# A change to a kernel

A Trainium2 kernel in Tile. Each change is traced through the code before it is run; then its result is given, and at the end why.

## The inputs

From the reference program:

~~~python
D_MODEL = 1024
BATCH = 1
SEQ = 512
DEPTH = 2
N_MIXERS = 4
EPS = 1e-6
D_FF = 2816
REL_BUCKETS = 32
REL_MAX_DIST = 2048
REL_HEADS = 8
A_HEADS = 8
A_HEAD_DIM = D_MODEL // A_HEADS
IDX_HEADS = 8
IDX_DIM = 64
TOPK_MAX = 256
Q_BLOCK = 128
A_SPLITS = (D_MODEL, 2 * D_MODEL, 3 * D_MODEL,
            3 * D_MODEL + IDX_HEADS * IDX_DIM,
            3 * D_MODEL + IDX_HEADS * IDX_DIM + IDX_DIM)
A_IN = 3 * D_MODEL + IDX_HEADS * IDX_DIM + IDX_DIM + IDX_HEADS
B_CHUNK = 128
B_HALF = 3 * D_MODEL
B_GROUPS = 8
C_KERNEL = 31
D_PAIRS = ((128, 1), (512, 4), (2048, 16))
D_NGROUPS = len(D_PAIRS)
D_HEADS = 8
D_HEAD_DIM = 64
D_BLOCK = 128
D_SPAN = D_BLOCK * max(dil for _, dil in D_PAIRS)
D_IN = 3 * D_NGROUPS * D_HEADS * D_HEAD_DIM
D_OUT = D_HEADS * D_HEAD_DIM
kernel_name = "hybrid_interleaved_dsa_gmlp_conv_dilated"
_drawn_inputs = setup_inputs
def setup_inputs(seed: int = 0) -> dict:
    key = jax.random.key(seed)
    ks = jax.random.split(key, 32)
    nrm = lambda k, shape, s: jax.random.normal(k, shape, jnp.float32) * s
    nA, nB, nC, nD = n_uses(0), n_uses(1), n_uses(2), n_uses(3)
    D = D_MODEL
    return {
        "x": nrm(ks[0], (BATCH, SEQ, D), 1.0),
        "norm_g": 1.0 + nrm(ks[1], (DEPTH, 3, D), 0.05),
        "final_g": 1.0 + nrm(ks[2], (D,), 0.05),
        "ffn_w_in": nrm(ks[3], (DEPTH, 2, D, 2 * D_FF), D ** -0.5),
        "ffn_w_out": nrm(ks[4], (DEPTH, 2, D_FF, D), D_FF ** -0.5),
        "rel_table": nrm(ks[5], (REL_BUCKETS, REL_HEADS), 0.5),
        "a_w_in": nrm(ks[6], (nA, D, A_IN), D ** -0.5),
        "a_w_out": nrm(ks[7], (nA, D, D), D ** -0.5),
        "b_w_in": nrm(ks[8], (nB, D, 2 * B_HALF), D ** -0.5),
        "b_b_in": nrm(ks[9], (nB, 2 * B_HALF), 0.02),
        "b_ln_g": 1.0 + nrm(ks[10], (nB, B_HALF), 0.05),
        "b_ln_b": nrm(ks[11], (nB, B_HALF), 0.02),
        "b_w_sp": nrm(ks[12], (nB, B_GROUPS, B_CHUNK, B_CHUNK), B_CHUNK ** -0.5),
        "b_b_sp": 1.0 + nrm(ks[13], (nB, B_GROUPS, B_CHUNK), 0.05),
        "b_w_out": nrm(ks[14], (nB, B_HALF, D), B_HALF ** -0.5),
        "c_w_pw1": nrm(ks[15], (nC, D, 2 * D), D ** -0.5),
        "c_b_pw1": nrm(ks[16], (nC, 2 * D), 0.02),
        "c_w_dw": nrm(ks[17], (nC, C_KERNEL, D), C_KERNEL ** -0.5),
        "c_b_dw": nrm(ks[18], (nC, D), 0.02),
        "c_ln_g": 1.0 + nrm(ks[19], (nC, D), 0.05),
        "c_ln_b": nrm(ks[20], (nC, D), 0.02),
        "c_w_pw2": nrm(ks[21], (nC, D, D), D ** -0.5),
        "c_b_pw2": nrm(ks[22], (nC, D), 0.02),
        "d_w_in": nrm(ks[23], (nD, D, D_IN), D ** -0.5),
        "d_w_out": nrm(ks[24], (nD, D_OUT, D), D_OUT ** -0.5),
    }
def setup_inputs(seed=0):
    import zlib
    import numpy as np
    out = dict(_drawn_inputs(seed))
    spreads = {}
    factors = {'b_b_in': 3.843, 'b_ln_g': 3.371, 'b_ln_b': 8.0, 'b_b_sp': 3.186}
    for name, (base, spread) in spreads.items():
        noise = np.random.default_rng([zlib.crc32(name.encode()), seed]).standard_normal(out[name].shape)
        drawn = base * np.exp(spread * noise) if base else spread * noise
        out[name] = __import__('jax').numpy.asarray(drawn.astype(out[name].dtype))
    for name, factor in factors.items():
        out[name] = (out[name] * factor).astype(out[name].dtype)
    return out
~~~

## The kernel

This version passes the check below. Parts that the changes do not touch are left out, as marked.

~~~python
import itertools
import math
from contextlib import ExitStack
import numpy as np
import concourse.bass as bass
import concourse.tile as tile
from concourse import mybir
from concourse.masks import make_identity
from concourse._compat import with_exitstack
F32 = mybir.dt.float32
F32R = mybir.dt.float32r
I32 = mybir.dt.int32
AF = mybir.ActivationFunctionType
ALU = mybir.AluOpType
PSUM = bass.MemoryType.PSUM
P = 128
D = 1024
S = 512
KD = D // P
NT = S // P
DFF = 2816
EPS = 1e-6
HEADS = 8
IDX_HEADS = 8
IDX_DIM = 64
TOPK = 128
BUCKETS = 32
MAX_DIST = 2048
BH = 3072
NBH = BH // P
GROUPS = 8
GT = NBH // GROUPS
MAGIC = float(0x5F3759DF)
NOT_CAUSAL = -3.0e38
TAKEN = -3.3e38
MASKED = -3.0e38
LOAD = 8
HALF = S // 2
CHUNKS = (3, 4, 3)
FFN_PLAN = "PPPP" + "SSS" + "P" * 8 + "SSSS" + "P" * 8 + "SSS" + "P" * 6
PLAN = FFN_PLAN + "P" * 37 + FFN_PLAN + FFN_PLAN + "P" * 72 + FFN_PLAN + "P" * 6
N_LOADS = sum(4 if k == "S" else 1 for k in PLAN)
N_PIECES = N_LOADS * LOAD
TBW = 640
class WeightStream:
    RINGS = {"raw": 4, "r22": 1, "w": 3, "x": 2}
    FORMS = 7
    def __init__(self, nc, pool, dram):
        self.nc, self.pool, self.dram = nc, pool, dram
        self.spool = None
        self.specs = []
        self.loads, self.units = [], []
        for kind in PLAN:
            base, n = len(self.units), len(self.loads)
            if kind == "P":
                self.loads.append(("raw", base))
                self.units.append(("P", n, 0))
            else:
                self.loads += [("raw", base + 4), ("raw", base + 4), ("r22", base + 6), ("raw", base + 5)]
                self.units += [("F", n, f) for f in range(self.FORMS)]
        self.used = {r: [] for r in self.RINGS}
        self.raw, self.conv = {}, {}
        self.sum = None
        self.loaded = self.converted = 0
        self.current, self.at = -1, LOAD
        self.half_done = False
        self.background = []
        self.pops = 1
        self.lo_engine = nc.vector
    def _free(self, ring, below):
        used, n = self.used[ring], self.RINGS[ring]
        return len(used) < n or used[-n] < below
    def _load_to(self, n, between=None):
        while self.loaded < min(n, N_LOADS):
            i = self.loaded
            ring, last = self.loads[i]
            if not self._free(ring, self.converted) or (ring == "r22" and self.spool is None):
                return
            if ring == "r22":
                t = self.spool.tile([P, LOAD * P], F32, tag="r22", bufs=1, name=f"raw{i}")
            else:
                t = self.pool.tile([P, LOAD * P], F32, tag="raw", bufs=4, name=f"raw{i}")
            self.used[ring].append(last)
            if between is None:
                self.nc.sync.dma_start(t, self.dram[i])
            else:
                half = LOAD // 2 * P
                self.nc.sync.dma_start(t[:, :half], self.dram[i, :, :half])
                between()
                self.nc.sync.dma_start(t[:, half:], self.dram[i, :, half:])
            self.raw[i] = t
            self.loaded += 1
    def _parts(self, u, ring):
        pool = self.pool if ring == "w" else self.spool
        hi = pool.tile([P, LOAD * P], F32R, tag=ring + "hi", bufs=self.RINGS[ring], name=f"whi{u}")
        lo = pool.tile([P, LOAD * P], F32R, tag=ring + "lo", bufs=self.RINGS[ring], name=f"wlo{u}")
        self.used[ring].append(u)
        self.conv[u] = (hi, lo)
        return hi, lo
    def _split(self, src, hi, lo, s=slice(0, LOAD * P)):
        self.nc.scalar.activation(hi[:, s], src[:, s], AF.Copy)
        self.lo_engine.tensor_tensor(lo[:, s], src[:, s], hi[:, s].bitcast(F32), op=ALU.subtract)
    def start(self, between):
        self._load_to(1, between)
    def first_half(self):
        hi, lo = self._parts(0, "w")
        self._split(self.raw[0], hi, lo, slice(0, LOAD // 2 * P))
        self.converted = 1
    def _source(self, i, f):
        r11, r21, r22, r12 = (self.raw.get(i + j) for j in range(4))
        tt = self.nc.vector.tensor_tensor
        if f == 0:
            return r11
        if f == 1:
            self.sum = self.spool.tile([P, LOAD * P], F32, tag="wsum", bufs=1, name=f"wsum{i}")
            tt(self.sum, r21, r22, op=ALU.add)
            return self.sum
        if f == 2:
            tt(self.sum, self.sum, r11, op=ALU.subtract)
            return self.sum
        if f == 3:
            return r12
        if f == 4:
            tt(r21, r11, r21, op=ALU.subtract)
            return r21
        if f == 5:
            tt(r12, r12, self.sum, op=ALU.subtract)
            return r12
        return r22
    def _convert_to(self, n):
        while self.converted < min(n, len(self.units)):
            u = self.converted
            kind, i, f = self.units[u]
            if kind == "F" and self.spool is None:
                break
            self._load_to(self.loaded + 4)
            rings = [r for r in ("w", "x")[:1 if kind == "P" else 2] if self._free(r, self.current)]
            if not rings:
                break
            src = self.raw[i] if kind == "P" else self._source(i, f)
            hi, lo = self._parts(u, rings[0])
            if kind == "P" and u < 3:
                for h in range(2):
                    self._split(src, hi, lo, slice(h * LOAD // 2 * P, (h + 1) * LOAD // 2 * P))
            else:
                self._split(src, hi, lo)
            self.conv.pop(u - 8, None)
            self.raw.pop(i - 8, None)
            self.converted += 1
            self._load_to(self.loaded + 4)
            if kind == "P":
                for _ in range(min(2 * self.pops, len(self.background))):
                    self.background.pop(0)()
    def _next(self):
        self.current += 1
        u = self.current
        if u:
            self._convert_to(u + 1 + min(4, u + 1))
        assert self.converted > u
        return u
    def take(self, *specs):
        if self.at == LOAD:
            u, self.at = self._next(), 0
            assert self.units[u][0] == "P"
        if self.current == 0 and self.at == LOAD // 2:
            self._split(self.raw[0], *self.conv[0], slice(LOAD // 2 * P, LOAD * P))
            self._convert_to(2)
        s = slice(self.at * P, (self.at + len(specs)) * P)
        self.at += len(specs)
        assert self.at <= LOAD
        self.specs += specs
        hi, lo = self.conv[self.current]
        return hi[:, s], lo[:, s]
    def form(self, f, specs):
        assert self.at == LOAD
        u = self._next()
        assert self.units[u][0] == "F" and self.units[u][2] == f
        if f == 0:
            self.specs += specs
        return self.conv[u]
    def background_until(self, done):
        while not done():
            self.background.pop(0)()
@with_exitstack
def tile_trunk(ctx: ExitStack, tc, specs_out, xT, wst, gT, rel, onehot, bu, bv, lng, lnb, wspT, bsp, out):
    nc = tc.nc
    const = ctx.enter_context(tc.tile_pool(name="const", bufs=1))
    wpool = ctx.enter_context(tc.tile_pool(name="wpool", bufs=1))
    small = ctx.enter_context(tc.tile_pool(name="small", bufs=1))
    psum = ctx.enter_context(tc.tile_pool(name="psum", bufs=1, space=PSUM))
    dram = ctx.enter_context(tc.tile_pool(name="dram", bufs=1, space=bass.MemoryType.DRAM))
    ctx.enter_context(tc.manual_schedule())
    counter = [0]
    def uname(s):
        counter[0] += 1
        return f"{s}_{counter[0]}"
    def pad(pool, size):
        pool.tile([P, size // 4], F32, name=uname("pad"))
    W = WeightStream(nc, wpool, wst)
    mm = nc.tensor.matmul
    def bank(tag="acc"):
        return psum.tile([P, 512], F32, tag=tag, bufs=4, name=uname(tag))
    H = [const.tile([P, S], F32, name=f"h{j}") for j in range(KD)]
    pad(const, 480)
    XH = [const.tile([P, S], F32R, name=f"xh{j}") for j in range(KD)]
    XL = [const.tile([P, S], F32R, name=f"xl{j}") for j in range(KD)]
    pad(const, 32)
    pad(small, 32)
    g_sb = const.tile([P, 7, KD], F32, name="g_sb")
# ... lines 210 to 215 left out
    ident = const.tile([P, P], F32, name="ident")
    make_identity(nc, ident)
    ones = const.tile([P, P], F32, name="ones")
    nc.vector.memset(ones, 1.0)
    ones_r = const.tile([P, P], F32R, name="ones_r")
    nc.scalar.activation(ones_r, ones, AF.Copy)
    def rsqrt(v, shape):
        i = small.tile(shape, I32, tag=f"s0_{shape[1]}", bufs=1, name=uname("nwi"))
        t = small.tile(shape, F32, tag=f"s1_{shape[1]}", bufs=1, name=uname("nwt"))
        y = small.tile(shape, F32, tag=f"nwy{shape[1]}", bufs=1, name=uname("nwy"))
        nc.vector.tensor_scalar(i, v.bitcast(I32), 1, None, op0=ALU.logical_shift_right)
        nc.vector.tensor_scalar(y.bitcast(I32), i, -1.0, MAGIC, op0=ALU.mult, op1=ALU.add)
        for _ in range(3):
            nc.vector.tensor_tensor(t, y, y, op=ALU.mult)
            nc.vector.scalar_tensor_tensor(t, t, -0.5, v, op0=ALU.mult, op1=ALU.mult)
            nc.vector.scalar_tensor_tensor(y, t, 1.5, y, op0=ALU.add, op1=ALU.mult)
        return y
    acc = [None]
    def weigh(j, norm):
        g = g_sb[:, norm, j:j + 1]
        nc.scalar.activation(XH[j], H[j], AF.Copy, scale=g)
        nc.vector.scalar_tensor_tensor(XL[j], H[j], g, XH[j].bitcast(F32), op0=ALU.mult, op1=ALU.subtract)
    def square(j, s=slice(0, S), adder=nc.vector):
        if j == 0:
            if s.start == 0:
                acc[0] = small.tile([P, S], F32, tag="acc", bufs=1, name=uname("sqacc"))
            nc.scalar.activation(acc[0][:, s], H[j][:, s], AF.Square)
        else:
            sq = small.tile([P, S], F32, tag="s0_512", bufs=1, name=uname("sq"))
            nc.scalar.activation(sq[:, s], H[j][:, s], AF.Square)
            adder.tensor_tensor(acc[0][:, s], acc[0][:, s], sq[:, s], op=ALU.add)
    def prepare(j, norm):
        weigh(j, norm)
        square(j)
    def token_scale(tag="aux"):
        ah = small.tile([P, S], F32R, tag="s0_512", bufs=1, name=uname("ah"))
        al = small.tile([P, S], F32R, tag="s1_512", bufs=1, name=uname("al"))
        nc.scalar.activation(ah, acc[0], AF.Copy)
        nc.vector.tensor_tensor(al, acc[0], ah.bitcast(F32), op=ALU.subtract)
        ps = bank(tag)
        mm(ps, ones_r, ah, start=True, stop=False)
        mm(ps, ones_r, al, start=False, stop=True)
        v = small.tile([P, S], F32, tag="ms", bufs=1, name=uname("ms"))
        nc.vector.tensor_scalar(v, ps, 1.0 / D, EPS, op0=ALU.mult, op1=ALU.add)
        return rsqrt(v, [P, S])
    def as_columns(rb):
        ps = bank("aux")
        for t in range(NT):
            nc.tensor.transpose(ps[:, t * P:(t + 1) * P], rb[:, t * P:(t + 1) * P], ident)
        c = small.tile([P, NT], F32, tag="rcol", bufs=1, name=uname("rcol"))
        nc.vector.tensor_copy(c, ps.rearrange("p (t q) -> p t q", q=P)[:, :, 0])
        return c
    def mul3(ps, w, x, first, last, **kw):
        (wh, wl), (xh, xl) = w, x
        mm(ps, wh, xh, start=first, stop=False, **kw)
        mm(ps, wh, xl, start=False, stop=False, **kw)
        mm(ps, wl, xh, start=False, stop=last, **kw)
    def x_parts(k):
        return XH[k], XL[k]
    def group(banks, cols, K, spec, parts=x_parts, hooks={}, stop=True):
        for k in range(K):
            for ps, c in zip(banks, cols):
                mul3(ps, W.take(spec(k, c)), parts(k), k == 0, stop and k == K - 1)
            if k in hooks:
                hooks[k]()
        if K in hooks:
            hooks[K]()
    def single(ps, c, K, spec, parts=x_parts):
        for k in range(K):
            mul3(ps, W.take(spec(k, c)), parts(k), k == 0, k == K - 1)
    def split(src, hi, lo):
        nc.scalar.activation(hi, src, AF.Copy)
        nc.vector.tensor_tensor(lo, src, hi.bitcast(F32), op=ALU.subtract)
    def scale_columns(ps):
        for t in range(NT):
            mm(ps[:, t:t + 1], acc[0][:, t * P:(t + 1) * P], ones[:, :1], start=True, stop=True)
        v = small.tile([P, NT], F32, tag="vcol", bufs=1, name=uname("vcol"))
        nc.vector.tensor_scalar(v, ps[:, :NT], 1.0 / D, EPS, op0=ALU.mult, op1=ALU.add)
        return rsqrt(v, [P, NT])
    def scale_rows(rc, ps):
        for t in range(NT):
            mm(ps[:, t * P:(t + 1) * P], rc[:, t:t + 1].broadcast_to([P, P]), ident, start=True, stop=True)
        rb = small.tile([P, S], F32, tag="nwy512", bufs=1, name=uname("rb"))
        rh = small.tile([P, S], F32, tag="ms", bufs=1, name=uname("rh"))
        nc.scalar.activation(rb, ps, AF.Copy)
        nc.scalar.activation(rh, ps, AF.Copy, scale=0.5)
        return rb, rh
    def ffn(layer, which, norm, finish, begin=None, hooks=None, parts=1):
        NJ = DFF // P
        KP = KD // 2
        n1, n2 = slice(0, HALF), slice(HALF, S)
        with tc.tile_pool(name=uname("ffn"), bufs=1) as fp:
            W.spool = fp
            pad(fp, 352 if begin else 448)
            TH = [fp.tile([P, 4, HALF], F32R, name=uname("th")) for _ in range(KP)]
            TL = [fp.tile([P, 4, HALF], F32R, name=uname("tl")) for _ in range(KP)]
            def gate_tile():
                return fp.tile([P, 2, S], F32, tag="gate", bufs=2, name=uname("gate"))
            def y_tiles():
                return (fp.tile([P, 2, S], F32R, tag="yh", bufs=4, name=uname("yh")),
                        fp.tile([P, 2, S], F32R, tag="yl", bufs=4, name=uname("yl")))
# ... lines 317 to 320 left out
            def sums(kp):
                xg, t = gate_tile(), gate_tile()
                for i in range(2):
                    k = 2 * kp + i
                    nc.scalar.activation(xg[:, i], H[k], AF.Copy, scale=g_sb[:, norm, k:k + 1])
                tt = nc.gpsimd.tensor_tensor
                tt(t[:, 0, n1], xg[:, 0, n2], xg[:, 0, n1], op=ALU.subtract)
                tt(t[:, 0, n2], xg[:, 1, n2], xg[:, 0, n2], op=ALU.subtract)
                tt(t[:, 1, n1], xg[:, 1, n2], t[:, 0, n1], op=ALU.subtract)
                tt(t[:, 1, n2], xg[:, 1, n1], t[:, 1, n1], op=ALU.subtract)
                split(t.rearrange("p a b -> p (a b)"), TH[kp].rearrange("p a b -> p (a b)"),
                      TL[kp].rearrange("p a b -> p (a b)"))
            def right(f, kp):
                if f in (0, 3, 5):
                    k, s = ((2 * kp, n1), (2 * kp + 1, n1), (2 * kp + 1, n2))[(0, 3, 5).index(f)]
                    return XH[k][:, s], XL[k][:, s]
                i = {1: 0, 4: 1, 2: 2, 6: 3}[f]
                return TH[kp][:, i], TL[kp][:, i]
            def spec_in(k, c):
                return ("ffn_w_in", (layer, which), k * P, [(0, c * P, P)])
            def spec_pairs(pair):
                return [spec_in(2 * kp + odd, col + pair + p)
                        for odd, col in ((0, 0), (0, NJ), (1, NJ), (1, 0)) for p in range(2) for kp in range(KP)]
            R, Y, later = {}, [], []
            def as_y(g):
                yh, yl = y_tiles()
                flat = "p a b -> p (a b)"
                nc.scalar.activation(yh.rearrange(flat), g.rearrange(flat), AF.Copy)
                later.append(lambda: nc.vector.tensor_tensor(yl.rearrange(flat), g.rearrange(flat),
                                                             yh.rearrange(flat).bitcast(F32), op=ALU.subtract))
                Y.append((yh, yl))
            def step():
                for _ in range(min(1, len(later))):
                    later.pop(0)()
            def flush():
                while later:
                    later.pop(0)()
            def plain_pairs(banks, g):
                for i in range(2):
                    nc.vector.tensor_tensor(g[:, i], banks[2 * i], R["b"], op=ALU.mult)
                nc.scalar.activation(g, g, AF.Silu)
                def up():
                    for i in range(2):
                        nc.vector.tensor_tensor(g[:, i], g[:, i], banks[2 * i + 1], op=ALU.mult)
                later.append(up)
                later.append(lambda: as_y(g))
            def two_pairs(pair, tag, between=()):
                A, B, C = bank(tag), bank(tag), bank(tag)
                g = gate_tile()
                specs = spec_pairs(pair)
                copies = {}
                def product(f, ps, first, last):
                    wh, wl = W.form(f, specs)
                    for p in range(2):
                        for kp in range(KP):
                            s = slice((p * KP + kp) * P, (p * KP + kp + 1) * P)
                            mul3(ps[:, p * HALF:(p + 1) * HALF], (wh[:, s], wl[:, s]), right(f, kp),
                                 first and kp == 0 and p == 0, last and kp == KP - 1, skip_group_check=True)
                def copy(name, ps):
                    copies[name] = fp.tile([P, S], F32, tag=name, bufs=1, name=uname(name))
                    nc.scalar.activation(copies[name], ps, AF.Copy)
                def halves(x):
                    return x.rearrange("p (q n) -> p q n", n=HALF)
                between = list(between)
                def tick():
                    if between:
                        between.pop(0)()
                    step()
                product(0, A, True, True)
                copy("m1", A)
                tick()
                product(1, C, True, True)
                copy("m5", C)
                tick()
                product(2, A, False, True)
                copy("u2", A)
                tick()
                product(3, B, True, True)
                nc.vector.tensor_tensor(g[:, :, n1], halves(B), halves(copies["m1"]), op=ALU.add)
                tick()
                product(4, A, False, True)
                copy("u3", A)
                nc.gpsimd.tensor_tensor(copies["u3"], copies["u3"], copies["m5"], op=ALU.add)
                tick()
                product(5, C, False, True)
                nc.vector.tensor_tensor(g[:, :, n2], halves(C), halves(copies["u2"]), op=ALU.add)
                nc.gpsimd.tensor_tensor(g, g, R["b"].unsqueeze(1).broadcast_to([P, 2, S]), op=ALU.mult)
                tick()
                product(6, A, False, True)
                flush()
                def up():
                    nc.vector.tensor_tensor(g[:, :, n1], g[:, :, n1], halves(A), op=ALU.mult)
                    nc.vector.tensor_tensor(g[:, :, n2], g[:, :, n2], halves(copies["u3"]), op=ALU.mult)
                later.append(lambda: nc.scalar.activation(g, g, AF.Silu))
                later.append(up)
                later.append(lambda: as_y(g))
            def scale():
                R["ps"] = R.get("ps") or bank("aux")
                R["c"] = scale_columns(R["ps"])
            def spread():
                R["b"], R["h"] = scale_rows(R["c"], R["ps"])
            banks = [bank() for _ in range(4)]
            group(banks, [0, NJ, 1, NJ + 1], KD, spec_in,
                  hooks={k: lambda k=k: (hooks[k]() if hooks else None, k == 3 and not hooks and scale(),
                                         k == 5 and not hooks and spread(), k % 2 and sums(k // 2))
                         for k in range(KD)})
            g0 = gate_tile()
            if hooks:
                R["ps"] = bank("aux")
            done, n_dp = 0, 0
            for ci, dps in enumerate(CHUNKS):
                p0, Y[:] = done, []
                done += 2 * dps
                if ci == 0:
                    done += 2
                for i in range(dps):
                    pair = 2 + 2 * n_dp
                    between = ()
                    if n_dp == 0:
                        between = [scale, spread, lambda: plain_pairs(banks, g0)]
                        between = between if hooks else between[2:]
                    two_pairs(pair, "acc" if n_dp % 2 else "aux", between)
# ... lines 443 to 445 left out
                tag0 = "acc" if n_dp % 2 else "aux"
                tag1 = "aux" if n_dp % 2 else "acc"
                def spec_out(k, c, p0=p0):
                    return ("ffn_w_out", (layer, which), (p0 + k) * P, [(0, c * P, P)])
                end = ci == len(CHUNKS) - 1
# ... lines 451 to 453 left out
                for at in range(0, S, n):
                    s = slice(at, at + n)
                    def y_parts(k):
                        return Y[k // 2][0][:, k % 2, s], Y[k // 2][1][:, k % 2, s]
                    def add(j, ps):
                        t = gate_tile()[:, 0]
                        nc.vector.tensor_tensor(t[:, s], ps[:, s], R["h"][:, s], op=ALU.mult)
                        nc.vector.tensor_tensor(H[j][:, s], H[j][:, s], t[:, s], op=ALU.add)
                        if end:
                            finish(j, s)
# ... lines 464 to 471 left out
    def load_table(oh_sb):
        rel_sb = bp.tile([BUCKETS, HEADS], F32, name="rel_sb")
        nc.gpsimd.dma_start(rel_sb, rel)
        nc.gpsimd.dma_start(oh_sb, onehot)
        return rel_sb, oh_sb
    def bias_rows(rel_sb, oh_sb, oh):
        rows = bp.tile([HEADS, TBW], F32, name="rows")
        rh = bp.tile([BUCKETS, HEADS], F32R, name="rh")
        rl = bp.tile([BUCKETS, HEADS], F32R, name="rl")
        nc.scalar.activation(oh, oh_sb, AF.Copy)
        split(rel_sb, rh, rl)
        for s in (slice(0, TBW // 2), slice(TBW // 2, TBW)):
            ps = bank("aux")
            mm(ps[:HEADS, :TBW // 2], rh, oh[:, s], start=True, stop=False)
            mm(ps[:HEADS, :TBW // 2], rl, oh[:, s], start=False, stop=True)
            nc.vector.tensor_copy(rows[:, s], ps[:HEADS, :TBW // 2])
        d = dram.tile([HEADS, P, TBW], F32, name="dist")
        nc.gpsimd.dma_start(d, rows.unsqueeze(1).broadcast_to([HEADS, P, TBW]))
        return d
    def mixer_a(dist, next_norm):
# ... lines 492 to 494 left out
        def spec_a(k, c):
            if c == "kw":
                return ("a_w_in", (0,), k * P, [(0, KI0, IDX_DIM), (IDX_DIM, WI0, IDX_HEADS)])
            return ("a_w_in", (0,), k * P, [(0, c, P)])
        with ExitStack() as stack:
            ap = stack.enter_context(tc.tile_pool(name="mixa", bufs=1))
            V = [ap.tile([P, D], F32, name=f"v{t}") for t in range(NT)]
            score = {b: ap.tile([P, (b + 1) * P], F32, name=f"score{b}") for b in range(1, NT)}
            pad(ap, 352)
            rq = ap.tile([P, NT], F32, name="rq")
            caus = ap.tile([P, P], F32, name="caus")
# ... lines 506 to 509 left out
            R = {}
            def scale():
                R["b"] = token_scale("acc")
            kw = bank()
# ... lines 514 to 516 left out
            QK = {}
            def projections(heads, tag):
                for h in heads:
                    for which in range(2):
# ... lines 521 to 524 left out
                        t = ap.tile([P, S], F32, tag="qk", bufs=12, name=uname("qk"))
# ... lines 526 to 530 left out
            def max8(b, m):
                m[0] = ap.tile([P, 8], F32, tag="m8", bufs=4, name=uname("m8"))
                nc.vector.max(m[0], score[b])
            def replace8(b, m):
                nc.vector.match_replace(out=score[b], in_to_replace=m[0], in_values=score[b], imm_value=TAKEN)
            def to_mask(b):
                nc.vector.tensor_scalar(score[b], score[b], (TAKEN + NOT_CAUSAL) / 2, MASKED,
                                        op0=ALU.is_gt, op1=ALU.mult)
                mask[b] = score[b]
            def top_k(b):
                m = [None]
                return [lambda: max8(b, m), lambda: replace8(b, m)] * (TOPK // 8) + [lambda: to_mask(b)]
            def interleave(a, b):
                pairs = [f for ab in zip(a, b) for f in ab]
                n = min(len(a), len(b))
                return pairs + a[n:] + b[n:]
            with tc.tile_pool(name="mixai", bufs=1) as ip:
                ki = ip.tile([P, S], F32, name="ki")
                kh = ip.tile([P, S], F32R, name="kh")
                kl = ip.tile([P, S], F32R, name="kl")
                wiT = ip.tile([IDX_DIM + IDX_HEADS, S], F32, name="wiT")
                wi = ip.tile([P, NT, IDX_HEADS], F32, name="wi")
# ... lines 553 to 560 left out
                for h in range(IDX_HEADS):
                    a, b = (lo, hi) if h % 2 == 0 else (hi, lo)
                    t = ip.tile([P, S], F32R, name=f"qs{h}")
# ... lines 564 to 581 left out
                def score_one(b, h):
# ... lines 583 to 588 left out
                    rl = ip.tile([P, S], F32, tag="rl", bufs=3, name=uname("rl"))
# ... lines 590 to 619 left out
            vp = stack.enter_context(tc.tile_pool(name="mixav", bufs=1))
            pad(vp, 352)
            O = {}
            first = []
            def spec_o(k, c):
                return ("a_w_out", (0,), k * P, [(0, c * P, P)])
            def out_first():
                first.extend(bank() for _ in range(4))
                for k in range(HEADS - 1):
                    while k not in O:
                        yield
                    for j in range(3):
                        mul3(first[j], W.take(spec_o(k, j)), O[k], k == 0, False)
                        yield
            fill = itertools.chain(projections(range(4, HEADS), "acc"), out_first())
            def filler(n):
                for _ in range(n):
                    next(fill, None)
            prob, tb, turned = {}, {}, {}
            def load_bias(h):
                t = vp.tile([P, S], F32, tag="tb", bufs=3, name=uname("tb"))
                nc.gpsimd.dma_start(t, bass.AP(tensor=dist.tensor, offset=dist.offset + h * P * TBW + P - 1,
                                               ap=[[TBW - 1, P], [1, S]]))
                tb[h] = t
            def logits(h, b):
# ... lines 645 to 647 left out
                lg = vp.tile([P, S], F32, tag="lg", bufs=2, name=uname("lg"))
                pr = vp.tile([P, S], F32, tag="pr", bufs=5, name=uname("pr"))
                st = vp.tile([P, 4], F32, tag="st", bufs=5, name=uname("st"))
# ... lines 651 to 658 left out
            def normalize(h, b):
                n = (b + 1) * P
                pr, st = prob[h, b]
                nc.vector.reciprocal(st[:, 3:4], st[:, 2:3])
                nc.vector.tensor_scalar(pr[:, :n], pr[:, :n], st[:, 3:4], None, op0=ALU.mult)
            def turn(h, b):
                n = (b + 1) * P
                pr, _ = prob.pop((h, b))
                ps = bank("aux")
                for j in range(b + 1):
                    nc.tensor.transpose(ps[:, j * P:(j + 1) * P], pr[:, j * P:(j + 1) * P], ident)
                pT = vp.tile([P, S], F32, tag="pT", bufs=2, name=uname("pT"))
                nc.scalar.activation(pT[:, :n], ps[:, :n], AF.Copy)
                turned[h, b] = pT
            po = [None]
            def values(h, b):
                if b == 0:
                    po[0] = first[3] if first else bank()
                pT = turned.pop((h, b))
                for j in range(b + 1):
                    mm(po[0][:, b * P:(b + 1) * P], V[j][:, h * P:(h + 1) * P], pT[:, j * P:(j + 1) * P],
                       start=j == 0, stop=j == b)
                if b == NT - 1:
                    oh = vp.tile([P, S], F32R, name=f"oh{h}")
                    ol = vp.tile([P, S], F32R, name=f"ol{h}")
                    split(po[0], oh, ol)
                    O[h] = (oh, ol)
# ... lines 686 to 707 left out
            def finish(j, ps):
                nc.vector.tensor_tensor(H[j], ps, H[j], op=ALU.add)
                prepare(j, next_norm)
# ... lines 711 to 723 left out
    def mixer_b(next_norm):
        with tc.tile_pool(name="mixb", bufs=1) as bp:
            V = [bp.tile([P, BH], F32, name=f"bv{t}") for t in range(NT)]
            wT = bp.tile([P, GROUPS, P], F32, name="wT")
            wsum = bp.tile([P, GROUPS, P], F32, name="wsum")
            bs = bp.tile([P, GROUPS, P], F32, name="bs")
            bu_sb = bp.tile([P, NBH], F32, name="bu_sb")
            lng_sb = bp.tile([P, NBH], F32, name="lng_sb")
            lnb_sb = bp.tile([P, NBH], F32, name="lnb_sb")
            stats = bp.tile([P, NT, 6, 6], F32, name="stats")
            mv = bp.tile([P, NT, 2], F32, name="mv")
            ve = bp.tile([P, NT], F32, name="ve")
            pad(bp, 96)
            R = {}
            with tc.tile_pool(name="mixbv", bufs=1) as vp:
                bias = vp.tile([P, BH], F32, name="bias")
# ... lines 740 to 748 left out
                for c in range(6):
# ... lines 750 to 769 left out
                    for t in range(NT):
                        z = vp.tile([P, 512], F32, tag="z", bufs=2, name=uname("z"))
# ... lines 772 to 782 left out
            def normalize(c, t):
                v = V[t][:, c * 512:(c + 1) * 512]
                nc.vector.tensor_scalar(v, v, mv[:, t, 0:1], rs[:, t:t + 1], op0=ALU.subtract, op1=ALU.mult)
                normed[0] += 1
            W.background += [lambda c=c, t=t: normalize(c, t) for c in range(6) for t in range(NT)]
            CH = 8
            with tc.tile_pool(name="mixbu", bufs=1) as up:
                Y = {}
                def u_part(d):
                    ps = bank("acc")
                    single(ps, d, KD, lambda k, c: ("b_w_in", (0,), k * P, [(0, c * P, P)]))
                    u = up.tile([P, S], F32, tag="u", bufs=3, name=uname("u"))
                    nc.vector.tensor_tensor(u, ps, rb, op=ALU.mult)
                    nc.scalar.activation(u, u, AF.Gelu_apprx_tanh, bias=bu_sb[:, d:d + 1])
                    return u
                def gated(d, u):
# ... lines 799 to 803 left out
                    t1 = up.tile([P, P], F32, tag="t1", bufs=2, name=uname("t1"))
                    nc.vector.scalar_tensor_tensor(t1, wsum[:, g, :], lnb_sb[:, d:d + 1], bs[:, g, :],
                                                   op0=ALU.mult, op1=ALU.add)
                    y = up.tile([P, NT, P], F32, tag="y", bufs=1, name=uname("y"))
# ... lines 808 to 812 left out
                    yh = up.tile([P, S], F32R, tag="byh", bufs=CH + 1, name=uname("byh"))
                    yl = up.tile([P, S], F32R, tag="byl", bufs=CH + 1, name=uname("byl"))
# ... lines 815 to 819 left out
                    def spec(k, c):
                        return ("b_w_out", (0,), (d0 + k) * P, [(0, c * P, P)])
# ... lines 822 to 839 left out
                out_part(NBH // CH - 1)
    def into(norm):
        return lambda j, s: prepare(j, norm)
    def behind(k):
        if k + 1 < KD:
            weigh(k + 1, 0)
        square(k, adder=nc.gpsimd)
        if k == 3:
            dist.append(bias_rows(*table))
    W.first_half()
    weigh(0, 0)
    with tc.tile_pool(name="bias", bufs=1) as bp:
        table, dist = [], []
        def begin(spare):
            oh, oh_sb = (t.rearrange("p a b -> p (a b)")[:BUCKETS, :TBW] for t in spare)
            table.extend(load_table(oh_sb.bitcast(F32)))
            table.append(oh)
# ... lines 857 to 864 left out
    def finish(j, s):
        if j < KD - 1:
            square(j, s)
        else:
            if not sq:
                sq.append(small.tile([P, S], F32, tag="s1_512", bufs=1, name="last_sq"))
            nc.scalar.activation(sq[0][:, s], H[j][:, s], AF.Square)
        nc.scalar.activation(H[j][:, s], H[j][:, s], AF.Copy, scale=g_sb[:, 6, j:j + 1])
        if s.start and j in (4, 5):
            (norm_scale if j == 4 else norm_rest)(slice(0, s.start), False)
    R = {}
    def norm_scale(s, end):
        sums = [bank("aux") for _ in range(nt)]
        for part in (acc[0], sq[0]):
            for t in range(nt):
                at = s.start + t * P
                mm(sums[t][:, :1], part[:, at:at + P], ones[:, :1], start=part is not sq[0], stop=part is sq[0])
        v = small.tile([P, nt], F32, tag="v", bufs=1, name=uname("v"))
        for t in range(nt):
            nc.vector.tensor_scalar(v[:, t:t + 1], sums[t][:, :1], 1.0 / D, EPS, op0=ALU.mult, op1=ALU.add)
        R["c"] = rsqrt(v, [P, nt])
    def norm_rest(s, end):
        rc = R["c"]
        ps = bank("aux")
# ... lines 889 to 891 left out
        rb = small.tile([P, S], F32, tag="nwy512", bufs=1, name=uname("last_rb"))
# ... lines 893 to 907 left out
def _buckets():
    m = np.arange(TBW)
    d = np.maximum(S - 1 - m, 0)
    half = BUCKETS // 2
    df = np.maximum(d, 1).astype(np.float32)
    large = half + (np.log(df / np.float32(half)) / np.float32(math.log(MAX_DIST / half))
                    * np.float32(BUCKETS - half)).astype(np.int32)
    b = np.where(d < half, d, np.minimum(large, BUCKETS - 1))
    return (np.arange(BUCKETS)[:, None] == b[None, :]).astype(np.float32)
def kernel(**inputs):
# ... lines 918 to 935 left out
    nc = bacc.Bacc("TRN2", target_bir_lowering=False, num_devices=1)
    aps = [nc.dram_tensor(f"in_{n}", v.shape, mybir.dt.from_np(v.dtype), kind="ExternalInput").ap()
           for n, v in arrays.items()]
    out = nc.dram_tensor("out_0", (KD, P, S), F32, kind="ExternalOutput").ap()
# ... lines 940 to 951 left out
~~~

## The check

Each version is built for the chip and then run in the instruction-level simulator with its race detector on. The run must end, and the outputs must be finite and agree with the reference within bounds. A version can fail by a data race, a semaphore race, a deadlock, NaN or inf, wrong values, a read of memory that it has not written, or a refusal by the build. The simulator fills memory that was never written with NaN and refuses most reads of bytes that still belong to an earlier tile. Tile gives a tile its slot at its first write; tiles of one tag take their slots in the order in which the code first writes them, while other ready work may be reordered; a deadlock over slots is found when the kernel is built.

## Change 1, to the kernel above

~~~diff
--- before.py
+++ after.py
@@ -36,14 +36,15 @@
 MASKED = -3.0e38
 LOAD = 8
 HALF = S // 2
-CHUNKS = (3, 4, 3)
-FFN_PLAN = "PPPP" + "SSS" + "P" * 8 + "SSSS" + "P" * 8 + "SSS" + "P" * 6
+PLAIN = 4
+CHUNKS = (2, 4, 3)
+FFN_PLAN = "P" * 8 + "SS" + "P" * 8 + "SSSS" + "P" * 8 + "SSS" + "P" * 6
 PLAN = FFN_PLAN + "P" * 37 + FFN_PLAN + FFN_PLAN + "P" * 72 + FFN_PLAN + "P" * 6
 N_LOADS = sum(4 if k == "S" else 1 for k in PLAN)
 N_PIECES = N_LOADS * LOAD
 TBW = 640
 class WeightStream:
-    RINGS = {"raw": 4, "r22": 1, "w": 3, "x": 2}
+    RINGS = {"raw": 4, "r22": 2, "w": 3, "x": 2}
     FORMS = 7
     def __init__(self, nc, pool, dram):
         self.nc, self.pool, self.dram = nc, pool, dram
@@ -61,8 +62,9 @@
         self.used = {r: [] for r in self.RINGS}
         self.raw, self.conv = {}, {}
         self.sum = None
+        self.source = {}
         self.loaded = self.converted = 0
-        self.current, self.at = -1, LOAD
+        self.current, self.at_unit, self.at = -1, -1, LOAD
         self.half_done = False
         self.background = []
         self.pops = 1
@@ -77,7 +79,7 @@
             if not self._free(ring, self.converted) or (ring == "r22" and self.spool is None):
                 return
             if ring == "r22":
-                t = self.spool.tile([P, LOAD * P], F32, tag="r22", bufs=1, name=f"raw{i}")
+                t = self.spool.tile([P, LOAD * P], F32, tag="r22", bufs=2, name=f"raw{i}")
             else:
                 t = self.pool.tile([P, LOAD * P], F32, tag="raw", bufs=4, name=f"raw{i}")
             self.used[ring].append(last)
@@ -106,44 +108,47 @@
         hi, lo = self._parts(0, "w")
         self._split(self.raw[0], hi, lo, slice(0, LOAD // 2 * P))
         self.converted = 1
-    def _source(self, i, f):
+    def _prepare(self, u):
+        if u in self.source or u >= len(self.units):
+            return True
+        kind, i, f = self.units[u]
+        if kind == "F" and self.spool is None:
+            return False
+        self._load_to(self.loaded + 4)
+        if kind == "P":
+            if i < self.loaded:
+                self.source[u] = self.raw[i]
+            return i < self.loaded
+        if i + (0, 2, 2, 3, 3, 3, 3)[f] >= self.loaded:
+            return False
         r11, r21, r22, r12 = (self.raw.get(i + j) for j in range(4))
         tt = self.nc.vector.tensor_tensor
-        if f == 0:
-            return r11
-        if f == 1:
-            self.sum = self.spool.tile([P, LOAD * P], F32, tag="wsum", bufs=1, name=f"wsum{i}")
-            tt(self.sum, r21, r22, op=ALU.add)
-            return self.sum
-        if f == 2:
-            tt(self.sum, self.sum, r11, op=ALU.subtract)
-            return self.sum
-        if f == 3:
-            return r12
-        if f == 4:
+        if f in (1, 2):
+            t = self.spool.tile([P, LOAD * P], F32, tag="wsum", bufs=2, name=f"wsum{u}")
+            tt(t, *((r21, r22) if f == 1 else (self.sum, r11)), op=ALU.add if f == 1 else ALU.subtract)
+            self.sum = t
+        elif f == 4:
             tt(r21, r11, r21, op=ALU.subtract)
-            return r21
-        if f == 5:
+        elif f == 5:
             tt(r12, r12, self.sum, op=ALU.subtract)
-            return r12
-        return r22
+        self.source[u] = (r11, self.sum, self.sum, r12, r21, r12, r22)[f]
+        return True
     def _convert_to(self, n):
         while self.converted < min(n, len(self.units)):
             u = self.converted
             kind, i, f = self.units[u]
-            if kind == "F" and self.spool is None:
+            rings = [r for r in ("w", "x")[:1 if kind == "P" else 2] if self._free(r, self.current)]
+            if not rings or not self._prepare(u):
                 break
-            self._load_to(self.loaded + 4)
-            rings = [r for r in ("w", "x")[:1 if kind == "P" else 2] if self._free(r, self.current)]
-            if not rings:
-                break
-            src = self.raw[i] if kind == "P" else self._source(i, f)
+            src = self.source.pop(u)
             hi, lo = self._parts(u, rings[0])
-            if kind == "P" and u < 3:
-                for h in range(2):
-                    self._split(src, hi, lo, slice(h * LOAD // 2 * P, (h + 1) * LOAD // 2 * P))
-            else:
-                self._split(src, hi, lo)
+            halves = 2 if kind == "P" and u < 3 else 1
+            for h in range(halves):
+                s = slice(h * LOAD // halves * P, (h + 1) * LOAD // halves * P)
+                self.nc.scalar.activation(hi[:, s], src[:, s], AF.Copy)
+                if h == halves - 1 and u + 1 < len(self.units) and self.units[u + 1][0] == "F":
+                    self._prepare(u + 1)
+                self.lo_engine.tensor_tensor(lo[:, s], src[:, s], hi[:, s].bitcast(F32), op=ALU.subtract)
             self.conv.pop(u - 8, None)
             self.raw.pop(i - 8, None)
             self.converted += 1
@@ -152,24 +157,30 @@
                 for _ in range(min(2 * self.pops, len(self.background))):
                     self.background.pop(0)()
     def _next(self):
-        self.current += 1
-        u = self.current
-        if u:
+        if self.current < self.at_unit + 1:
+            self.current = self.at_unit + 1
+        u = self.at_unit = self.current
+        if u and self.units[u][0] == "P":
             self._convert_to(u + 1 + min(4, u + 1))
+        if self.converted <= u:
+            self._convert_to(u + 1)
         assert self.converted > u
         return u
+    def ahead(self):
+        self.current = self.at_unit + 1
+        self._convert_to(self.current + 5)
     def take(self, *specs):
         if self.at == LOAD:
             u, self.at = self._next(), 0
             assert self.units[u][0] == "P"
-        if self.current == 0 and self.at == LOAD // 2:
+        if self.at_unit == 0 and self.at == LOAD // 2:
             self._split(self.raw[0], *self.conv[0], slice(LOAD // 2 * P, LOAD * P))
             self._convert_to(2)
         s = slice(self.at * P, (self.at + len(specs)) * P)
         self.at += len(specs)
         assert self.at <= LOAD
         self.specs += specs
-        hi, lo = self.conv[self.current]
+        hi, lo = self.conv[self.at_unit]
         return hi[:, s], lo[:, s]
     def form(self, f, specs):
         assert self.at == LOAD
@@ -318,18 +329,20 @@
             pad(fp, 256)
             if begin:
                 begin(spare)
+            def temp(name):
+                return fp.tile([P, S], F32, tag=name, bufs=1, name=uname(name))
             def sums(kp):
-                xg, t = gate_tile(), gate_tile()
+                xg, t = [temp("m1"), temp("m5")], [temp("u2"), temp("u3")]
                 for i in range(2):
                     k = 2 * kp + i
-                    nc.scalar.activation(xg[:, i], H[k], AF.Copy, scale=g_sb[:, norm, k:k + 1])
-                tt = nc.gpsimd.tensor_tensor
-                tt(t[:, 0, n1], xg[:, 0, n2], xg[:, 0, n1], op=ALU.subtract)
-                tt(t[:, 0, n2], xg[:, 1, n2], xg[:, 0, n2], op=ALU.subtract)
-                tt(t[:, 1, n1], xg[:, 1, n2], t[:, 0, n1], op=ALU.subtract)
-                tt(t[:, 1, n2], xg[:, 1, n1], t[:, 1, n1], op=ALU.subtract)
-                split(t.rearrange("p a b -> p (a b)"), TH[kp].rearrange("p a b -> p (a b)"),
-                      TL[kp].rearrange("p a b -> p (a b)"))
+                    nc.scalar.activation(xg[i], H[k], AF.Copy, scale=g_sb[:, norm, k:k + 1])
+                tt = nc.vector.tensor_tensor
+                tt(t[0][:, n1], xg[0][:, n2], xg[0][:, n1], op=ALU.subtract)
+                tt(t[0][:, n2], xg[1][:, n2], xg[0][:, n2], op=ALU.subtract)
+                tt(t[1][:, n1], xg[1][:, n2], t[0][:, n1], op=ALU.subtract)
+                tt(t[1][:, n2], xg[1][:, n1], t[1][:, n1], op=ALU.subtract)
+                for i in range(2):
+                    split(t[i], *(x[kp][:, 2 * i:2 * i + 2].rearrange("p a b -> p (a b)") for x in (TH, TL)))
             def right(f, kp):
                 if f in (0, 3, 5):
                     k, s = ((2 * kp, n1), (2 * kp + 1, n1), (2 * kp + 1, n2))[(0, 3, 5).index(f)]
@@ -355,8 +368,8 @@
             def flush():
                 while later:
                     later.pop(0)()
-            def plain_pairs(banks, g):
-                for i in range(2):
+            def plain_pairs(banks, g, begun=0):
+                for i in range(begun, 2):
                     nc.vector.tensor_tensor(g[:, i], banks[2 * i], R["b"], op=ALU.mult)
                 nc.scalar.activation(g, g, AF.Silu)
                 def up():
@@ -369,15 +382,18 @@
                 g = gate_tile()
                 specs = spec_pairs(pair)
                 copies = {}
-                def product(f, ps, first, last):
+                def product(f, ps, first, last, name=None):
                     wh, wl = W.form(f, specs)
                     for p in range(2):
                         for kp in range(KP):
                             s = slice((p * KP + kp) * P, (p * KP + kp + 1) * P)
                             mul3(ps[:, p * HALF:(p + 1) * HALF], (wh[:, s], wl[:, s]), right(f, kp),
                                  first and kp == 0 and p == 0, last and kp == KP - 1, skip_group_check=True)
+                    if name:
+                        copy(name, ps)
+                    W.ahead()
                 def copy(name, ps):
-                    copies[name] = fp.tile([P, S], F32, tag=name, bufs=1, name=uname(name))
+                    copies[name] = temp(name)
                     nc.scalar.activation(copies[name], ps, AF.Copy)
                 def halves(x):
                     return x.rearrange("p (q n) -> p q n", n=HALF)
@@ -386,25 +402,21 @@
                     if between:
                         between.pop(0)()
                     step()
-                product(0, A, True, True)
-                copy("m1", A)
+                product(0, A, True, True, "m1")
                 tick()
-                product(1, C, True, True)
-                copy("m5", C)
+                product(1, C, True, True, "m5")
                 tick()
-                product(2, A, False, True)
-                copy("u2", A)
+                product(2, A, False, True, "u2")
                 tick()
                 product(3, B, True, True)
                 nc.vector.tensor_tensor(g[:, :, n1], halves(B), halves(copies["m1"]), op=ALU.add)
                 tick()
-                product(4, A, False, True)
-                copy("u3", A)
-                nc.gpsimd.tensor_tensor(copies["u3"], copies["u3"], copies["m5"], op=ALU.add)
+                product(4, A, False, True, "u3")
+                nc.vector.tensor_tensor(copies["u3"], copies["u3"], copies["m5"], op=ALU.add)
                 tick()
                 product(5, C, False, True)
                 nc.vector.tensor_tensor(g[:, :, n2], halves(C), halves(copies["u2"]), op=ALU.add)
-                nc.gpsimd.tensor_tensor(g, g, R["b"].unsqueeze(1).broadcast_to([P, 2, S]), op=ALU.mult)
+                nc.vector.tensor_tensor(g, g, R["b"].unsqueeze(1).broadcast_to([P, 2, S]), op=ALU.mult)
                 tick()
                 product(6, A, False, True)
                 flush()
@@ -419,26 +431,55 @@
                 R["c"] = scale_columns(R["ps"])
             def spread():
                 R["b"], R["h"] = scale_rows(R["c"], R["ps"])
+            def hook(k):
+                if hooks:
+                    hooks[k]()
+                elif k in (3, 5):
+                    (scale if k == 3 else spread)()
+                if k > 4 and not hooks:
+                    sums(k - 5)
             banks = [bank() for _ in range(4)]
-            group(banks, [0, NJ, 1, NJ + 1], KD, spec_in,
-                  hooks={k: lambda k=k: (hooks[k]() if hooks else None, k == 3 and not hooks and scale(),
-                                         k == 5 and not hooks and spread(), k % 2 and sums(k // 2))
-                         for k in range(KD)})
-            g0 = gate_tile()
+            group(banks, [0, NJ, 1, NJ + 1], KD, spec_in, hooks={k: lambda k=k: hook(k) for k in range(KD)})
+            g = [gate_tile() for _ in range(2)]
+            rest = [bank("aux") for _ in range(2)]
+            if not hooks:
+                plain_pairs(banks, g[0])
+            else:
+                R["ps"] = bank("aux")
+            single(rest[0], 2, KD, spec_in)
+            sums(0) if hooks else sums(3)
+            step()
+            single(rest[1], NJ + 2, KD, spec_in)
             if hooks:
-                R["ps"] = bank("aux")
+                scale()
+                sums(1)
+            step()
+            rest.append(bank("aux"))
+            single(rest[2], 3, KD, spec_in)
+            if hooks:
+                spread()
+                nc.vector.tensor_tensor(g[1][:, 0], rest[0], R["b"], op=ALU.mult)
+                plain_pairs(banks, g[0])
+                sums(2)
+            step()
+            rest.append(bank("aux"))
+            single(rest[3], NJ + 3, KD, spec_in)
+            if hooks:
+                sums(3)
+            flush()
             done, n_dp = 0, 0
             for ci, dps in enumerate(CHUNKS):
-                p0, Y[:] = done, []
+                p0 = done
+                if ci:
+                    Y.clear()
                 done += 2 * dps
                 if ci == 0:
-                    done += 2
+                    done += PLAIN
                 for i in range(dps):
-                    pair = 2 + 2 * n_dp
+                    pair = PLAIN + 2 * n_dp
                     between = ()
                     if n_dp == 0:
-                        between = [scale, spread, lambda: plain_pairs(banks, g0)]
-                        between = between if hooks else between[2:]
+                        between = [lambda: plain_pairs(rest, g[1], 1 if hooks else 0)]
                     two_pairs(pair, "acc" if n_dp % 2 else "aux", between)
                     n_dp += 1
                 flush()
@@ -843,7 +884,7 @@
     def behind(k):
         if k + 1 < KD:
             weigh(k + 1, 0)
-        square(k, adder=nc.gpsimd)
+        square(k)
         if k == 3:
             dist.append(bias_rows(*table))
     W.first_half()
@@ -933,7 +974,7 @@
         "wspT": c(a["b_w_sp"][0].transpose(2, 0, 1)),
         "bsp": c(a["b_b_sp"][0].reshape(GROUPS * P)),
     }
-    nc = bacc.Bacc("TRN2", target_bir_lowering=False, num_devices=1)
+    nc = bacc.Bacc("TRN2", target_bir_lowering=False, num_devices=1, dynamic_dma_scratch_size=8192)
     aps = [nc.dram_tensor(f"in_{n}", v.shape, mybir.dt.from_np(v.dtype), kind="ExternalInput").ap()
            for n, v in arrays.items()]
     out = nc.dram_tensor("out_0", (KD, P, S), F32, kind="ExternalOutput").ap()
~~~

### Trace

1. Inventory, in diff order.
- Constants: `PLAIN = 4`, `CHUNKS = (2, 4, 3)`, a new `FFN_PLAN`. Ring `r22` goes 1 to 2.
- `WeightStream`: `source` and `at_unit` are added, `_source` becomes `_prepare`, and `wsum` gets two buffers. `_prepare(u + 1)` is issued between the hi and lo halves of a split. `_next` no longer converts ahead for F units, and `ahead` is added.
- `sums`: temporaries m1, m5, u2, u3 replace gate tiles, and the arithmetic moves from gpsimd to vector.
- `plain_pairs` takes `begun`. `product` makes its copy and then calls `W.ahead()`. Three gpsimd adds or multiplies move to vector.
- `ffn`: four more plain columns in `rest` (tag aux), `hook`, Y filled before the chunk loop.
- `behind`: the adder is vector. `Bacc`: DMA scratch is 8192.

2. Does the plan match the takes? The group takes 4 columns x 8 = 32 pieces, and four `single` calls take 32 more, so 64 pieces = 8 P units. Chunk 0 has 2 pairs of 2 plus 4 = 8 tiles. Its output takes 8 x 8 = 64 pieces = 8 P. Chunk 1 gives 8 tiles, 8 P. Chunk 2 gives 6 tiles, 48 pieces, 6 P. The sum 8+8+6 = 22 = NJ. Pairs start at 4 and end at 20, covering 20 and 21. The counts close.

3. Space: one more r22 tile is 4096 bytes and one more wsum is 4096 bytes, together 8192. The scratch falls by 8192 from the 16 KiB that the Trainium skill's SBUF size table gives. Growth is balanced. The bias broadcast is 8 x 128 = 1024 rows, 64 per engine, at 16 bytes about 1 KiB. No overflow of the ring is shown.

4. Does `_prepare` keep the forms right? f=1 gives r21+r22. f=2 gives that minus r11, into a second wsum. f=4 overwrites r21 with r11-r21, and r21 was last read as r21 in f=1. f=5 makes r12 minus the f=2 sum, and runs between the hi and lo of f=4. The raw r12 was read by f=3, whose lo was issued earlier. f=6 is r22. The tuple index picks `self.sum` as updated. During f=2's lo, `_prepare` for f=3 writes nothing. The two wsum tiles are live at once (f=1's lo reads the first after f=2's prepare wrote the second), and two slots exist. Values hold.

5. `sums` in F32 temporaries: t[0] holds the n1 and n2 halves for TH indices 0 and 1, t[1] for 2 and 3. The slices `2*i:2*i+2` match. Four temps of one buffer are released before the next `sums` and before `product` copies. In the hooked call all four sums run before the first product. In the other call sums(0..2) run at k=5,6,7 and sums(3) after `rest[0]`. All TH and TL are written before `right` reads them.

6. Gate slots: g[0] and g[1] take two. The pair's `g` is first written after product 3, and g[0] was flushed before the loop. Y order is g[0], g[1], then the pairs, and four slots hold chunk 0's four. This closes.

7. PSUM tag aux has `bufs=4`. Hooked call: rest[0], rest[1], `R["ps"]`, rest[2] fill four. `spread()` is the last use of ps, and `g[1][:, 0]` reads rest[0] for the last time. Two slots are then free before rest[3], which takes one. A takes the other at product 0. Live are rest[1], rest[2], rest[3] and A: four. The count fits in the hooked case with a free pool.

8. The call without hooks: `scale()` at k=3 writes ps and `spread()` at k=5 ends it. Then `rest` has four aux banks, first written by the four `single` calls. `plain_pairs(banks, g[0])` touches only acc banks. Nothing reads any `rest` bank before the loop, since the early `rest[0]` product stands under `if hooks`.

9. Entering the loop with n_dp = 0, `two_pairs(pair, "acc" if n_dp % 2 else "aux", between)` gives A, B, C tag aux. A's first write is `product(0, A, True, True, "m1")`. The readers of `rest` are in `between`, popped by the `tick()` after that product. So A is a fifth live aux tile, and needs rest[0]'s release, which comes from a vector multiply written later.

10. Can that multiply run anyway? It reads rest[0] and R["b"], not A, so the question is what precedes it on VectorE. Trace the rings. At u=5, units 6 and 7 go to w, 8 and 9 to x. At u=6 unit 10 goes to w, and at u=7 unit 11 goes to w (7,10,11). Product 0 uses unit 8, in x. After it `ahead()` sets `current = 9` and calls `_convert_to(14)`. Unit 12: w has `used[-3]` = 7 < 9, slot of unit 7, harmless. Unit 13: x has `used[-2]` = 8 < 9, so it takes unit 8's slot.

11. Are unit 13's sources loaded? r12 needs `used[-4]` = 6 below converted, which holds at 7 or more, so f=5 is ready. Its hi activation and its VectorE lo subtraction overwrite what product 0 reads, so both wait for product 0's matmuls. The lo stands in VectorE order before `plain_pairs(rest, ...)`.

12. The chain: product 0 waits for an aux bank. The bank waits for the multiply reading rest[0]. The multiply stands behind unit 13's lo. That lo waits for product 0. The kernel enters `tc.manual_schedule()`, so the written order is what each engine gets. Only a scheduler lifting the multiply over the blocked lo would break the cycle. The old code had its plain banks in acc, with aux free for A, B and C.

13. Is the call without hooks reached? The calls are left out, but `begin=None, hooks=None` are defaults and `into(norm)` prepares squares for a scale at k=3. Several feed-forwards plainly use that branch.

14. Remaining: `behind` on vector for the adder is legal in SBUF. The moved multiplies have SBUF operands. No PSUM operand reaches gpsimd.

15. Weighing: plan, forms, sums and space close. The standing fault is the fifth aux bank in feed-forwards without hooks, with its only releasing reads written after the blocked write and behind a conversion that waits for it. The forecast is a slot deadlock found at build, with doubt only over reordering under the manual schedule.

Verdict before the run: it deadlocks (chance of passing: 39 in 100).

### Result

The version deadlocked.

~~~text
DeadlockException: Deadlock detected!
Tile aux_635_6137 (needed by I-6141, InstMatmult from kernel.py::281) is waiting for a slot of tag 'aux' of pool 'psum' (bufs=4); all of that tag's slots are held by aux_625_5981, aux_626_5982, aux_633_6077, aux_634_6107.
Tile raw118_6176 (needed by I-6177, InstDMACopy from kernel.py::87) is waiting for a slot of tag 'raw' of pool 'wpool' (bufs=4); all of that tag's slots are held by raw112_5923, raw114_5990, raw115_6036, raw116_6172.
If the tiles on a line above must be live at the same time, raise bufs= for their tag or give some of them another tag.
  line 982, in kernel: with tile.TileContext(nc) as tc:
~~~

## Trying a fix

Steps 8 to 12 found this: aux_635_6137 is A of the first pair, and the four holders are `rest`. The raw118_6176 line follows from it: raw112_5923 awaits f=4's conversion, whose hi stands behind the m1 copy. Starting on acc and flipping all three tag lines keeps the alternation.

~~~diff
--- before.py
+++ after.py
@@ -481,10 +481,10 @@
                     if n_dp == 0:
                         between = [lambda: plain_pairs(rest, g[1], 1 if hooks else 0)]
-                    two_pairs(pair, "acc" if n_dp % 2 else "aux", between)
+                    two_pairs(pair, "aux" if n_dp % 2 else "acc", between)
                     n_dp += 1
                 flush()
                 n_k = done - p0
-                tag0 = "acc" if n_dp % 2 else "aux"
-                tag1 = "aux" if n_dp % 2 else "acc"
+                tag0 = "aux" if n_dp % 2 else "acc"
+                tag1 = "acc" if n_dp % 2 else "aux"
                 def spec_out(k, c, p0=p0):
                     return ("ffn_w_out", (layer, which), (p0 + k) * P, [(0, c * P, P)])
~~~

Both kinds of call flush the readers of the four acc banks before the loop, so A, B and C find slots. The first tick reads out all of `rest` before the second pair needs aux. With nine pairs the last output again takes aux then acc, as with ten before. No space changes. The main risk is a left-out output line or a later fault hidden by this build stop. Chance of passing: 85 in 100.

The patched version passed the check.

The run confirms the tag flip, in the simulator and not on a chip. The patch cures the fault: pair 0 now takes banks whose reads are already written. No order is added, and no part of the change is given up. No run tested the `tag0` and `tag1` lines without the `two_pairs` line. The forecast's "the last output again takes aux then acc" rests on left-out lines for how the tags are used.

## Why change 1 failed

The deciding rule comes from the code and the message: a read that frees a slot must not be queued behind work that waits for that slot, because `manual_schedule()` keeps each engine's written order. Before the change, `plain_pairs(banks, g0)` also came after product 0, but it read acc banks while A, B and C took aux, so no read that the first pair's slots needed was written late.

On a chip. The build stops while the instructions are being ordered, so no program exists and nothing reaches a chip.

The trace in hindsight. Steps 8, 9 and 12 decided it and hold: four `rest` banks, a fifth aux tile, and a releasing multiply behind a conversion.

Step 10 is false in "harmless": unit 12's w slot is free, but its hi stands behind the `m1` copy on ScalarE, so its lo already blocks VectorE, before unit 13. Step 10 is also false in "At u=5, units 6 and 7 go to w": `_free("w", 4)` lets unit 6 in at u=4, and only unit 7 goes to w at u=5; the ring at u=7 is still 7, 10, 11.

Step 1 is false in "Three gpsimd adds or multiplies": the diff moves two in `two_pairs`, the add into `u3` and the multiply of `g` by `R["b"]`; `sums` and the adder of `behind` are listed apart.

Step 3 is false in "64 per engine, at 16 bytes about 1 KiB": the slowest dim is 8 heads, so by the Trainium skill's page "DMA: Bandwidth & Descriptors" the 1024 rows fall on 8 engines, 128 each, 2 KiB.

Step 13 rested on left-out calls; the failing build shows that the branch is reached. It also settles step 12's doubt about reordering. The patched version passed, so the space, the forms and the sums that the trace cleared hid no second fault that the check finds.

To carry over. When plain PSUM banks are kept live into the next product under a manual schedule, count that tag's live tiles. Then check on every engine that the read freeing a slot is not queued behind a copy or a conversion that needs the waiting product.
